# A change to a kernel

A Trainium2 kernel in Tile for eight cores. Each change is traced through the code before it is run; then its result is given, and at the end why.

## The inputs

From the reference program:

~~~python
D_MODEL = 1024
BATCH = 1
SEQ = 512
DEPTH = 2
HEAD_DIM = 64
EPS = 1e-6
N_BRANCH = 3
CONV_WIDTH = D_MODEL
CONV_KERNEL = 31
RET_HEADS = 4
RET_QK_DIM = D_MODEL // RET_HEADS
RET_V_DIM = 2 * RET_QK_DIM
RET_CHUNK = 128
RET_THETA = 10000.0
ATTN_HEADS = D_MODEL // HEAD_DIM
ATTN_KV_HEADS = 4
ATTN_WINDOW = 128
ATTN_BLOCK = 128
ROPE_THETA = 500000.0
ROPE_DIM = HEAD_DIM // 4
IN_SPLITS = (
    2 * CONV_WIDTH,
    CONV_WIDTH,
    RET_HEADS * RET_QK_DIM,
    RET_HEADS * RET_QK_DIM,
    RET_HEADS * RET_V_DIM,
    RET_HEADS * RET_V_DIM,
    ATTN_HEADS * HEAD_DIM,
    ATTN_KV_HEADS * HEAD_DIM,
    ATTN_KV_HEADS * HEAD_DIM,
    ATTN_HEADS * HEAD_DIM,
    N_BRANCH * D_MODEL,
)
IN_WIDTH = sum(IN_SPLITS)
kernel_name = 'hybrid_conv_retention_swa_encoder'
_drawn_inputs = setup_float32
def setup_float32(seed: int = 0) -> dict:
    key = jax.random.key(0)
    ks = jax.random.split(key, 18)
    nrm = jax.random.normal
    f32 = jnp.float32
    ret_base = jnp.log(-jnp.log1p(-(2.0 ** (-5.0 - jnp.arange(RET_HEADS, dtype=f32)))))
    return {
        'x': nrm(ks[0], (BATCH, SEQ, D_MODEL), f32),
        'norm_g': 1.0 + 0.02 * nrm(ks[1], (DEPTH, D_MODEL), f32),
        'w_in': nrm(ks[2], (DEPTH, D_MODEL, IN_WIDTH), f32) * D_MODEL ** -0.5,
        'b_gate': 0.1 * nrm(ks[3], (DEPTH, N_BRANCH * D_MODEL), f32),
        'conv_dw': nrm(ks[4], (DEPTH, CONV_KERNEL, CONV_WIDTH), f32) * CONV_KERNEL ** -0.5,
        'conv_b': 0.02 * nrm(ks[5], (DEPTH, CONV_WIDTH), f32),
        'conv_ln_g': 1.0 + 0.02 * nrm(ks[6], (DEPTH, CONV_WIDTH), f32),
        'conv_ln_b': 0.02 * nrm(ks[7], (DEPTH, CONV_WIDTH), f32),
        'ret_decay': ret_base + 0.05 * nrm(ks[8], (DEPTH, 2, RET_HEADS), f32),
        'q_norm_g': 1.0 + 0.02 * nrm(ks[9], (DEPTH, HEAD_DIM), f32),
        'k_norm_g': 1.0 + 0.02 * nrm(ks[10], (DEPTH, HEAD_DIM), f32),
        'attn_sink': 0.5 * nrm(ks[11], (DEPTH, ATTN_HEADS), f32),
        'w_conv_out': nrm(ks[12], (DEPTH, CONV_WIDTH, D_MODEL), f32) * CONV_WIDTH ** -0.5,
        'w_ret_out': nrm(ks[13], (DEPTH, RET_HEADS * RET_V_DIM, D_MODEL), f32) * (RET_HEADS * RET_V_DIM) ** -0.5,
        'w_attn_out': nrm(ks[14], (DEPTH, ATTN_HEADS * HEAD_DIM, D_MODEL), f32) * (ATTN_HEADS * HEAD_DIM) ** -0.5,
        'w_out': nrm(ks[15], (DEPTH, D_MODEL, D_MODEL), f32) * D_MODEL ** -0.5,
    }
def setup_float32(seed=0):
    import zlib
    import numpy as np
    out = dict(_drawn_inputs(seed))
    spreads = {}
    factors = {'b_gate': 2.757,
     'conv_b': 5.323,
     'conv_ln_g': 8.0,
     'conv_ln_b': 8.0,
     'q_norm_g': 8.0,
     'k_norm_g': 8.0,
     'attn_sink': 8.0}
    for name, (base, spread) in spreads.items():
        noise = np.random.default_rng([zlib.crc32(name.encode()), seed]).standard_normal(out[name].shape)
        drawn = base * np.exp(spread * noise) if base else spread * noise
        out[name] = __import__('jax').numpy.asarray(drawn.astype(out[name].dtype))
    for name, factor in factors.items():
        out[name] = (out[name] * factor).astype(out[name].dtype)
    return out
def setup_inputs():
    return {k: jnp.asarray(v).astype(jnp.bfloat16) for k, v in setup_float32(0).items()}
~~~

## The kernel

This version passes the check below. Parts that the changes do not touch are left out, as marked.

~~~python
import math
from contextlib import nullcontext
import numpy as np
import ml_dtypes
from concourse import mybir
import concourse.bass as bass
from concourse.kernels.custom_comms.operand import DstId, remote_transfer
from concourse.kernels.custom_comms.subchip_allgather import NODE, plan
from concourse.libnrt import PhysicalAddress
A = mybir.AluOpType
AF = mybir.ActivationFunctionType
AX = mybir.AxisListType
BF = mybir.dt.bfloat16
F32 = mybir.dt.float32
EPS = 1e-6
OFF = dict(a=0, b=1024, cg=2048, rq=3072, rk=4096, rv=5120, rg=7168, aq=9216, ak=10240, av=10496, ag=10752, gl=11776)
def input_shard_spec():
    return {}
def _consts():
    bf = ml_dtypes.bfloat16
    ident = np.eye(128, dtype=np.float32)
    pos = np.arange(512, dtype=np.float32)
# ... lines 23 to 42 left out
    i32 = np.tile(np.eye(32, dtype=np.float32), (4, 1))
    return dict(taps=taps.reshape(62, 288).astype(bf), i32=i32.astype(bf), ident=ident.astype(bf), rcs=np.stack([rcos, rsin], 1).astype(bf), arope=arope.astype(np.float32),
                mask=mask.astype(bf), wsel=w.reshape(8, 32))
def kernel(tc, ins, outs):
    nc = tc.nc
    out = outs[0]
    G = [list(range(8))]
    C = {k: nc.inline_tensor(v, name="tbl_" + k) for k, v in _consts().items()}
# ... lines 51 to 57 left out
    def pair_exchange(dst, src, tag):
        with tc.collective(replica_groups=G, shared_outs=[dst], sems=1, stream=tag) as cc:
            for arm in tc.SwitchCoreId([mybir.EngineType.Pool], n=arms):
                me = plan(2, arm.node_id_4 & 1)[arm.pa.phys]
                moves = []
                for w in me.writes:
                    pa = PhysicalAddress.from_phys(w.dst)
                    moves.append(remote_transfer(dst_ids=[DstId(rid=pa.rid, pnc=pa.pnc)], dma_engine_mask=w.engines,
                                                 remote_sem=cc.sems[0].sem, src=src, dst=dst[:, me.rank]))
                cc.remote_dma_fused(moves)
            return cc.wait_inc(cc.sems[0], 16, acquire=[dst]).ins
    def exchange(dst, src, tag, **pat):
        with tc.collective(replica_groups=G, shared_outs=[dst], sems=1, stream=tag) as cc:
            (recv,) = cc.sems
            inc = cc.remote_dma_broadcast_einops(dst, src, remote_sem=recv, **pat)
            sent = nc.cur_bb.bb.instructions[-1]
            cc.wait_inc(recv, inc, acquire=[dst])
        return sent
    with tc.sbuf_pool(name="const", bufs=1) as cp, tc.sbuf_pool(name="wgt", bufs=1) as wp, \
            tc.sbuf_pool(name="act", bufs=1) as ap, tc.sbuf_pool(name="tmp", bufs=2) as tp, \
            tc.psum_pool(name="mm", bufs=6) as mm, tc.psum_pool(name="tr", bufs=2) as tr, \
            tc.manual_schedule(engines={mybir.EngineType.PE, mybir.EngineType.SP}):
        warm = cp.tile([128, 1], F32, name="warm")
        nc.vector.memset(warm[:], 0.0)
        nc.scalar.activation(out=warm[:], in_=warm[:], func=AF.Sqrt)
        rels = ap.tile([128, 2, 896], F32, name="rels", tag="rall0")
        rel, relp = rels[:, 0, :], rels[:, 1, :]
        nc.gpsimd.iota(rel, pattern=[[1, 896]], base=-384, channel_multiplier=-1, allow_small_or_imprecise_dtypes=True)
        nc.vector.tensor_scalar(out=relp, in0=rel, scalar1=0.0, scalar2=None, op0=A.max)
        split = nc.vector.tensor_scalar(out=rel, in0=rel, scalar1=0.0, scalar2=None, op0=A.min).ins
        xt = ap.tile([128, 4, 1024], BF, name="xt", tag="call")
        ident = cp.tile([128, 128], BF, name="ident")
        ng = cp.tile([16, 128], BF, name="ng")
        V = cp.tile([72, 128], BF, name="V")
        own = bass.ds(pid * 128, 128)
        nc.scalar.dma_start(out=ident[:], in_=C["ident"][:, :])
        nc.scalar.dma_start(out=ng[:], in_=ins["norm_g"][:, :].rearrange("l (k p) -> (l k) p", p=128))
        for rb in range(2):
            (nc.sync if rb % 2 == 0 else nc.scalar).dma_start(out=xt[:, rb, :], in_=ins["x"][0, rb * 128:(rb + 1) * 128, :])
        rcs = cp.tile([128, 2, 512], BF, name="rcs")
        arope = cp.tile([128, 4, 32], F32, name="arope")
        qkg = cp.tile([128, 2, 2, 64], BF, name="qkg")
        i32 = cp.tile([128, 32], BF, name="i32")
        rdec = cp.tile([128, 2, 2], BF, name="rdec")
        sinkb = cp.tile([128, 2, 2], BF, name="sinkb")
        mask = cp.tile([128, 384], BF, name="mask")
        cbrow = cp.tile([128, 2, 128], BF, name="cbrow")
        wsel = cp.tile([128, 8, 4], F32, name="wsel")
        xo = ap.tile([64, 1024], BF, name="xo", tag="xo")
        nc.gpsimd.dma_start(out=rdec[:], in_=ins["ret_decay"][:, :, bass.ds(halfg, 1)].rearrange("l t o -> (l t) o").unsqueeze(0).to_broadcast([128, 4, 1]).rearrange("p (l t) o -> p l (t o)", l=2))
        nc.gpsimd.dma_start(out=sinkb[:], in_=ins["attn_sink"][:, bass.ds(pidg * 2, 2)].unsqueeze(0).to_broadcast([128, 2, 2]))
        nc.gpsimd.dma_start(out=qkg[:, :, 0, :], in_=ins["q_norm_g"][:, :].unsqueeze(0).to_broadcast([128, 2, 64]))
        nc.gpsimd.dma_start(out=qkg[:, :, 1, :], in_=ins["k_norm_g"][:, :].unsqueeze(0).to_broadcast([128, 2, 64]))
        nc.gpsimd.dma_start(out=i32[:], in_=C["i32"][:, :])
        shift = cp.tile([62, 4, 72], BF, name="shift")
        nc.gpsimd.dma_start(out=shift[:].rearrange("p j n -> p (j n)"), in_=C["taps"][:, :])
        nc.gpsimd.dma_start(out=arope[:], in_=C["arope"][:, :, :])
        nc.gpsimd.dma_start(out=cbrow[:], in_=ins["conv_b"][:, bass.ds(pidg * 128, 128)].unsqueeze(0).to_broadcast([128, 2, 128]))
        nc.gpsimd.dma_start(out=wsel[:].rearrange("p a b -> p (a b)"), in_=C["wsel"][bass.ds(pidg, 1), :].to_broadcast([128, 32]))
        for u in range(2):
            nc.gpsimd.dma_start(out=xo[32 * u:32 * u + 32, :], in_=ins["x"][0, bass.ds(pidg * 32 + 256 * u, 32), :])
        LNG = 62
        def seg(l, dst, off, width, sel):
            nc.sync.dma_start(out=dst, in_=ins["w_in"][l][:, bass.ds(sel * width + off, width)].rearrange("(k p) c -> p k c", p=128))
        def wtile(shape, name, after=None):
            t = wp.tile(shape, BF, name=name)
            if after is not None:
                nc.vector.tensor_copy(out=t[0:1, 0, 0:1], in_=after)
            return t
        def load_v(l, W, after=None):
            W["early"] = wtile([128, 8, 1024], "w_early", after)
            W["vqkv"] = W["early"][:, :, 0:512]
            seg(l, W["vqkv"][:, :, 0:256], OFF["rv"], 256, pid)
        def load_qkv(l, W):
            seg(l, W["vqkv"][:, :, 256:384], OFF["aq"], 128, pid)
            seg(l, W["vqkv"][:, :, 384:448], OFF["ak"], 64, half)
            seg(l, W["vqkv"][:, :, 448:512], OFF["av"], 64, half)
        def load_r(l, W, after=None):
            W["r"] = W["early"][:, :, 512:768]
            if after is not None:
                nc.vector.tensor_copy(out=W["r"][0:1, 0, 0:1], in_=after)
            nc.sync.dma_start(out=W["r"], in_=ins["w_in"][l][:, bass.ds(roff + OFF["rq"], 256)].rearrange("(k p) c -> p k c", p=128))
        def load_ba(l, W):
            W["b"], W["a"] = W["early"][:, :, 768:896], W["early"][:, :, 896:1024]
            seg(l, W["b"], OFF["b"], 128, pid)
            seg(l, W["a"], OFF["a"], 128, pid)
        LATE = dict(ag=(OFF["ag"], 128), cg=(OFF["cg"], 128), rg=(OFF["rg"], 256), gl0=(OFF["gl"], 128), gl1=(OFF["gl"] + 1024, 128), gl2=(OFF["gl"] + 2048, 128))
        OUTS = dict(attn=("w_attn_out", 8), conv=("w_conv_out", 8), ret=("w_ret_out", 16))
        def load(l, W, names, after=None):
            for n in names:
                if n in LATE:
                    W[n] = wtile([128, 8, LATE[n][1]], "w_" + n, after)
                    seg(l, W[n][:], *LATE[n], pid)
                elif n in OUTS:
                    W[n] = wtile([128, OUTS[n][1], 128], "wo_" + n, after)
                    nc.sync.dma_start(out=W[n][:], in_=ins[OUTS[n][0]][l, :, bass.ds(pid * 128, 128)].rearrange("(k p) c -> p k c", p=128))
                else:
                    W[n] = wtile([128, 8, 1024], "wo_out", after)
                    nc.sync.dma_start(out=W[n][:], in_=ins["w_out"][l].rearrange("(k p) c -> p k c", p=128))
                after = None
        W = {}
        load_v(0, W)
        for rb in range(2, 4):
            nc.sync.dma_start(out=xt[:, rb, :], in_=ins["x"][0, rb * 128:(rb + 1) * 128, :])
        load_r(0, W)
        nc.sync.dma_start(out=V[0:62, :], in_=ins["conv_dw"][:, :, :].rearrange("l k c -> (l k) c")[:, own])
        nc.sync.dma_start(out=V[62:64, :], in_=ins["conv_ln_g"][:, own])
        nc.sync.dma_start(out=V[64:66, :], in_=ins["conv_ln_b"][:, own])
        nc.sync.dma_start(out=V[66:72, :], in_=ins["b_gate"][:, :].rearrange("l (b d) -> (l b) d", b=3)[:, own])
        load_qkv(0, W)
        nc.sync.dma_start(out=rcs[:], in_=C["rcs"][:, :, :])
# ... lines 169 to 171 left out
        epsb = cp.tile([128, 1], F32, name="epsb")
        nc.vector.memset(epsb[:], EPS)
        onesm = cp.tile([128, 512], BF, name="onesm")
        nc.vector.memset(onesm[:], 1.0)
        def keep_clock(n):
            ps = mm.tile([128, 512], F32, name="mmp")
            for _ in range(n):
                nc.tensor.matmul(ps[:], onesm[:, 0:128], onesm[:], start=True, stop=True)
        keep_clock(4)
        def rsqrt(y, x, n, p=128):
            i = tp.tile([128, 32], mybir.dt.int32, name="rsi")
            t = tp.tile([128, 32], F32, name="rst")
            nc.vector.tensor_scalar(out=i[0:p, 0:n], in0=x.bitcast(mybir.dt.int32), scalar1=1, scalar2=None, op0=A.logical_shift_right)
            nc.vector.tensor_scalar(out=y.bitcast(mybir.dt.int32), in0=i[0:p, 0:n], scalar1=-1.0, scalar2=float(0x5f1ffff9), op0=A.mult, op1=A.add)
            for c, d in ((0.703952253, 0.703952253 * 2.38924456), (0.5, 1.5)):
                nc.vector.scalar_tensor_tensor(out=t[0:p, 0:n], in0=y, scalar=-c, in1=y, op0=A.mult, op1=A.mult)
                nc.vector.tensor_tensor(out=t[0:p, 0:n], in0=t[0:p, 0:n], in1=x, op=A.mult)
                nc.vector.scalar_tensor_tensor(out=y, in0=t[0:p, 0:n], scalar=d, in1=y, op0=A.add, op1=A.mult)
        gps = tr.tile([128, 2, 512], BF, name="trp")
        nc.tensor.transpose(gps[:, 0, 0:16], ng[:], ident[0:16, 0:16])
        VG = cp.tile([128, 16], F32, name="VG")
        with tc.issue_after(split):
            nc.vector.tensor_copy(out=VG[:], in_=gps[:, 0, 0:16])
        hT = ap.tile([128, 8, 512], BF, name="hT", tag="hT")
        ss0 = cp.tile([128, 4], F32, name="ss0")
        rs0 = cp.tile([128, 4], F32, name="rs0")
        keep_clock(7)
        last_root = None
        def square(rb):
            r1 = slice(rb, rb + 1)
            sq = tp.tile([128, 1024], BF, name="sq", tag="sq")
            if rb % 2 == 0:
                nc.scalar.activation(out=sq[:], in_=xt[:, rb, :], func=AF.Square, accum_out=ss0[:, r1])
            else:
                nc.vector.tensor_tensor_reduce(out=sq[:], in0=xt[:, rb, :], in1=xt[:, rb, :], scale=1.0, scalar=0.0, op0=A.mult, op1=A.add,
                                               accum_out=ss0[:, r1])
        raw = ap.tile([128, 8, 512], BF, name="raw", tag="aall")
        rsb = cp.tile([128, 512], BF, name="rsb")
        rows = [None] * 4
        rv = ap.tile([128, 4, 256], BF, name="rv")
        def turn(rb):
            ps = tr.tile([128, 2, 512], BF, name="trp")
            psv = ps[:].rearrange("p a (b r) -> p (a b) r", b=4)
            for k in range(8):
                nc.tensor.transpose(psv[:, k, :], xt[:, rb, k * 128:(k + 1) * 128], ident[:])
            rs_ = slice(rb * 128, (rb + 1) * 128)
            for k in range(4):
                nc.scalar.activation(out=raw[:, k, rs_], in_=psv[:, k, :], func=AF.Copy, scale=VG[:, k:k + 1])
            nc.vector.tensor_tensor(out=raw[:, 4:8, rs_], in0=psv[:, 4:8, :], in1=VG[:, 4:8].unsqueeze(2).to_broadcast([128, 4, 128]), op=A.mult)
        def root(rb):
            r1 = slice(rb, rb + 1)
            last = nc.scalar.activation(out=ss0[:, r1], in_=ss0[:, r1], func=AF.Sqrt, scale=1.0 / 1024, bias=epsb[:]).ins
            nc.vector.reciprocal(out=rs0[:, r1], in_=ss0[:, r1])
            dg = tp.tile([128, 128], BF, name="dg")
            nc.vector.tensor_scalar(out=dg[:], in0=ident[:], scalar1=rs0[:, r1], scalar2=None, op0=A.mult)
            return dg, last
        def row_v(W, rb):
            rows[rb] = mm.tile([128, 512], F32, name="mmp")
            for k in range(8):
                nc.tensor.matmul(rows[rb][:, 0:256], raw[:, k, rb * 128:(rb + 1) * 128], W["vqkv"][:, k, 0:256], start=(k == 0), stop=(k == 7))
            nc.scalar.activation(out=rv[:, rb, :], in_=rows[rb][:, 0:256], func=AF.Copy, scale=rs0[:, rb:rb + 1])
        def norm(rb, dg):
            rs_ = slice(rb * 128, (rb + 1) * 128)
            ps = mm.tile([128, 512], F32, name="mmp")
            nc.tensor.matmul(ps[:, 0:128], onesm[:, 0:128], dg[:], start=True, stop=True)
            nc.scalar.copy(out=rsb[:, rs_], in_=ps[:, 0:128])
            return nc.vector.tensor_tensor(out=hT[:, :, rs_], in0=raw[:, :, rs_], in1=rsb[:, rs_].unsqueeze(1).to_broadcast([128, 8, 128]), op=A.mult).ins
        turn(0)
        keep_clock(2)
        square(0)
        turn(1)
        square(1)
        dg0, _ = root(0)
        row_v(W, 0)
        turn(2)
        norm(0, dg0)
        square(2)
        dg1, _ = root(1)
        row_v(W, 1)
        turn(3)
        norm(1, dg1)
        square(3)
        dg2, _ = root(2)
        row_v(W, 2)
        norm(2, dg2)
        dg3, last_root = root(3)
        row_v(W, 3)
        last_xs = norm(3, dg3)
        VH = cp.tile([128, 10], F32, name="VH")
        def channel_vectors():
            vps = tr.tile([128, 2, 512], BF, name="trp")
            nc.tensor.transpose(vps[:, 0, 0:72], V[:, :], ident[0:72, 0:72])
            nc.vector.tensor_copy(out=VH[:, 0:4], in_=vps[:, 0, LNG:LNG + 4])
            nc.vector.tensor_scalar(out=VH[:, 4:10], in0=vps[:, 0, LNG + 4:72], scalar1=0.5, scalar2=None, op0=A.mult)
        def constants():
            K = {}
            K["qkgf"] = cp.tile([128, 2, 3, 64], F32, name="qkgf")
            for h in range(2):
                nc.vector.tensor_copy(out=K["qkgf"][:, :, h, :], in_=qkg[:, :, 0, :])
            nc.vector.tensor_scalar(out=K["qkgf"][:, :, 2, :], in0=qkg[:, :, 1, :], scalar1=-0.125, scalar2=None, op0=A.mult)
            K["sinkf"] = cp.tile([128, 2, 2], F32, name="sinkf")
            nc.vector.tensor_copy(out=K["sinkf"][:], in_=sinkb[:])
            K["nsink"] = cp.tile([128, 2, 2], F32, name="nsink")
            nc.vector.tensor_scalar(out=K["nsink"][:], in0=sinkb[:], scalar1=-1.0, scalar2=None, op0=A.mult)
            return K
        def make_bands():
            lg = cp.tile([128, 2, 2], F32, name="lg")
            nc.scalar.activation(out=lg[:], in_=rdec[:], func=AF.Exp)
            nlgf = cp.tile([128, 2], F32, name="nlgf")
            nc.vector.tensor_scalar(out=nlgf[:], in0=lg[:, :, 0], scalar1=-1.0, scalar2=None, op0=A.mult)
            m16 = cp.tile([128, 1], F32, name="m16")
            nc.gpsimd.memset(m16[:], -math.log(16.0))
            ex = ap.tile([128, 4, 896], BF, name="bandex", tag="rall1")
            def product(l):
                nc.scalar.activation(out=ex[:, 2 * l, :], in_=relp, func=AF.Exp, scale=nlgf[:, l:l + 1], bias=m16[:])
                nc.scalar.activation(out=ex[:, 2 * l + 1, :], in_=rel, func=AF.Exp, scale=lg[:, l, 1:2])
                bnd = cp.tile([128, 896], BF, name=f"band{l}")
                nc.gpsimd.tensor_tensor(out=bnd[:], in0=ex[:, 2 * l, :], in1=ex[:, 2 * l + 1, :], op=A.mult)
                return bnd
            return product
        def make_taps():
            ps = mm.tile([128, 512], F32, name="mmp")
            for j in range(4):
                for g in range(4):
                    nc.tensor.matmul(ps[32 * j:32 * j + 32, g * 72:(g + 1) * 72], V[0:62, 32 * g:32 * g + 32], shift[:, j, :], start=True, stop=True)
            Q = cp.tile([128, 4, 2, 9, 4], BF, name="tapQ")
            nc.scalar.copy(out=Q[:].rearrange("p g l m s -> p (g l m s)"), in_=ps[:, 0:288])
            return Q
        def new_diag(l, after=None):
            D = cp.tile([128, 4, 9, 128], BF, name=f"diag{l}", tag="diag")
            if after is not None:
                nc.vector.tensor_copy(out=D[0:1, :, 0, 0], in_=after)
            return D
        def fill_diag(l, D, Q, gs):
            for g in gs:
                nc.gpsimd.tensor_tensor(out=D[:, g].rearrange("p m (s c) -> p (m s) c", c=32),
                                        in0=Q[:, g, l].rearrange("p m s -> p (m s)").unsqueeze(2).to_broadcast([128, 36, 32]),
                                        in1=i32[:].unsqueeze(1).to_broadcast([128, 36, 32]), op=A.mult)
        V4 = cp.tile([128, 4, 136], BF, name="V4")
        nc.gpsimd.memset(V4[:], 0.0)
        with tc.issue_after(last_xs):
            K = constants()
        diag = []
        xT = None
        for l in range(2):
            def colproj(w, c0=0):
                ps = mm.tile([128, 512], F32, name="mmp")
                for k in range(8):
                    nc.tensor.matmul(ps[:], w[:, k, c0:c0 + 128], hT[:, k, :], start=(k == 0), stop=(k == 7))
                return ps
            if l == 1:
                rv = ap.tile([128, 4, 256], BF, name="rv")
            aqk = ap.tile([128, 4, 192], F32, name="aqk")
            av = ap.tile([128, 4, 64], BF, name="av")
            qn = ap.tile([128, 4, 256], BF, name="qn")
            qn4 = qn[:].rearrange("p b (h d) -> p b h d", d=64)
            av4 = aqk[:].rearrange("p b (h d) -> p b h d", d=64)
            def attn_norm(u):
                b = slice(2 * u, 2 * u + 2)
                sqk = tp.tile([128, 2, 192], F32, name="sqk")
                nc.vector.tensor_tensor(out=sqk[:], in0=aqk[:, b], in1=aqk[:, b], op=A.mult)
                sa = tp.tile([128, 6], F32, name="sa")
                nc.vector.tensor_reduce(out=sa[:], in_=sqk[:].rearrange("p b (h d) -> p (b h) d", d=64), op=A.add, axis=AX.X)
                nc.vector.tensor_scalar(out=sa[:], in0=sa[:], scalar1=1.0 / 64, scalar2=EPS, op0=A.mult, op1=A.add)
                ra = tp.tile([128, 6], F32, name="ra")
                rsqrt(ra[:], sa[:], 6)
                nc.vector.tensor_tensor(out=aqk[:, b], in0=aqk[:, b], in1=K["qkgf"][:, l].rearrange("p h d -> p (h d)").unsqueeze(1).to_broadcast([128, 2, 192]), op=A.mult)
                r1 = tp.tile([128, 2, 3, 16], F32, name="r1")
                r2 = tp.tile([128, 2, 3, 16], F32, name="r2")
                def rope(lo, hi):
                    return arope[:, b, lo:hi].unsqueeze(2).to_broadcast([128, 2, 3, hi - lo])
                def norm(w):
                    return ra[:].rearrange("p (b h) -> p b h", h=3).unsqueeze(3).to_broadcast([128, 2, 3, w])
                nc.vector.tensor_tensor(out=r1[:], in0=av4[:, b, :, 0:16], in1=rope(0, 16), op=A.mult)
                nc.vector.tensor_tensor(out=r2[:, :, :, 0:8], in0=av4[:, b, :, 8:16], in1=rope(16, 24), op=A.mult)
                nc.vector.tensor_tensor(out=r2[:, :, :, 8:16], in0=av4[:, b, :, 0:8], in1=rope(24, 32), op=A.mult)
                nc.vector.tensor_tensor(out=av4[:, b, :, 0:16], in0=r1[:], in1=r2[:], op=A.add)
                nc.vector.tensor_tensor(out=qn4[:, b, 0:3, :], in0=av4[:, b], in1=norm(64), op=A.mult)
                nc.scalar.copy(out=qn[:, b, 192:256], in_=qn[:, b, 128:192])
            rt = ap.tile([128, 2, 512], BF, name="rt")
            def ret_qk():
                p1 = colproj(W["r"], 0)
                p2 = colproj(W["r"], 128)
                q = tp.tile([128, 2, 512], BF, name="qraw")
                nc.scalar.copy(out=q[:, 0, :], in_=p1[:])
                nc.scalar.copy(out=q[:, 1, :], in_=p2[:])
                m1 = tp.tile([128, 2, 512], BF, name="m1", tag="sq")
                m2 = tp.tile([128, 2, 512], BF, name="m2", tag="xs")
                nc.vector.tensor_tensor(out=m1[:, 0, :], in0=q[:, 0, :], in1=rcs[:, 0, :], op=A.mult)
                nc.vector.tensor_tensor(out=m2[:, 1, :], in0=q[:, 0, :], in1=rcs[:, 1, :], op=A.mult)
                nc.vector.tensor_tensor(out=m1[:, 1, :], in0=q[:, 1, :], in1=rcs[:, 0, :], op=A.mult)
                nc.vector.tensor_tensor(out=m2[:, 0, :], in0=q[:, 1, :], in1=rcs[:, 1, :], op=A.mult)
                nc.vector.tensor_tensor(out=rt[:, 0, :], in0=m1[:, 0, :], in1=m2[:, 0, :], op=A.subtract)
                nc.vector.tensor_tensor(out=rt[:, 1, :], in0=m1[:, 1, :], in1=m2[:, 1, :], op=A.add)
            if l == 0:
                channel_vectors()
                Q = make_taps()
                diag.append(new_diag(0))
                fill_diag(0, diag[0], Q, range(2))
                ret_qk()
                with tc.issue_after(last_root):
                    band_product = make_bands()
                    band = [band_product(0)]
            for rb in range(4):
                rs_ = slice(rb * 128, (rb + 1) * 128)
                if l == 0:
                    ps, c0 = rows[rb], 256
                else:
                    ps, c0 = mm.tile([128, 512], F32, name="mmp"), 0
                for k in range(8):
                    nc.tensor.matmul(ps[:, c0:512], hT[:, k, rs_], W["vqkv"][:, k, c0:512], start=(k == 0), stop=(k == 7))
                nc.vector.tensor_copy(out=aqk[:, rb, :], in_=ps[:, 256:448])
                if l == 1:
# ... lines 385 to 390 left out
            qk = ap.tile([128, 2, 1024], BF, name="qk")
            arrival = pair_exchange(qk[:], rt[:].rearrange("p t f -> p (t f)"), f"q_{l}")
            load(l, W, ("out", "gl0", "gl1", "attn") + (("conv", "ret") if l == 0 else ()), after=rt[0:1, 1, 511:512])
            if l == 0:
                with tc.issue_after(arrival):
                    fill_diag(0, diag[0], Q, range(2, 4))
            pb = colproj(W["b"])
            tb = tp.tile([128, 512], BF, name="tanh")
            last_act = nc.scalar.activation(out=tb[:], in_=pb[:], func=AF.Tanh, scale=0.5).ins
            if l == 0:
                with tc.issue_after(last_act):
                    band.append(band_product(1))
            pa = colproj(W["a"])
            vd = tp.tile([128, 4, 128], BF, name="vd")
            nc.vector.scalar_tensor_tensor(out=vd[:].rearrange("p j t -> p t j"), in0=tb[:].rearrange("p (t j) -> p t j", j=4), scalar=1.0,
# ... lines 406 to 415 left out
            def silu(ps, name):
                g = ap.tile([128, 512], BF, name=name)
                with tc.issue_after(last_exp[0]), tc.issue_after(last_exp[1]):
                    nc.scalar.activation(out=g[:], in_=ps[:], func=AF.Silu)
                return g
            gl = {}
            def branch_gate(b):
                ps = colproj(W[f"gl{b}"])
                t = ap.tile([128, 512], BF, name=f"gl{b}")
                nc.scalar.activation(out=t[:], in_=ps[:], func=AF.Tanh, scale=0.5, bias=VH[:, 4 + 3 * l + b:5 + 3 * l + b])
                gl[b] = t
            nmx = tp.tile([128, 8], F32, name="nmx")
            sm = tp.tile([128, 8], F32, name="sm")
            es = tp.tile([128, 8], F32, name="es")
            rec = tp.tile([128, 8], F32, name="rec")
            pp = {}
            def window(nb):
                ks, ke = max(0, nb - 1) * 128, min(4, nb + 2) * 128
                return ks, ke - ks, ks - (nb - 1) * 128
            def scores(h, nb):
                c = h * 4 + nb
                ks, n, wo = window(nb)
                ps = mm.tile([128, 512], F32, name="mmp")
                nc.tensor.matmul(ps[:, 0:n], qkT[64 * h:64 * h + 64, 0, nb * 128:(nb + 1) * 128], qkT[64 * h:64 * h + 64, 1, ks:ks + n],
                                 start=True, stop=True)
                s = tp.tile([128, 384], F32, name="sc")
                nc.vector.tensor_tensor_reduce(out=s[:, 0:n], in0=ps[:, 0:n], in1=mask[:, wo:wo + n], scale=1.0,
                                               scalar=K["nsink"][:, l, h:h + 1], op0=A.add, op1=A.min, accum_out=nmx[:, c:c + 1])
                p = ap.tile([128, 384], BF, name=f"p{c}")
                last = nc.scalar.activation(out=p[:, 0:n], in_=s[:, 0:n], func=AF.Exp, scale=-1.0, bias=nmx[:, c:c + 1], accum_out=sm[:, c:c + 1]).ins
                pp[c] = p
                return last
            def softmax_sum(h):
                cs = slice(4 * h, 4 * h + 4)
                last = nc.scalar.activation(out=es[:, cs], in_=nmx[:, cs], func=AF.Exp, bias=K["sinkf"][:, l, h:h + 1]).ins
                nc.vector.tensor_tensor(out=sm[:, cs], in0=sm[:, cs], in1=es[:, cs], op=A.add)
                nc.vector.reciprocal(out=rec[:, cs], in_=sm[:, cs])
                return last
            sT = ap.tile([128, 4, 512], BF, name="sT", tag="sT")
            def ret_scores(jb):
                ps = mm.tile([128, 512], F32, name="mmp")
                for t in range(2):
                    nc.tensor.matmul(ps[:], qk[:, 1, t * 512 + jb * 128:t * 512 + (jb + 1) * 128], qk[:, 0, t * 512:(t + 1) * 512], start=(t == 0), stop=(t == 1))
                nc.vector.tensor_tensor(out=sT[:, jb, :], in0=ps[:], in1=band[l][:, 384 - jb * 128:896 - jb * 128], op=A.mult)
            for jb in range(2):
                ret_scores(jb)
            branch_gate(2)
            tps = tr.tile([128, 2, 512], BF, name="trp")
            for rb in range(4):
                nc.tensor.transpose(tps[:, 0, rb * 128:(rb + 1) * 128], qn[:, rb, 0:128], ident[:])
                nc.tensor.transpose(tps[:, 1, rb * 128:(rb + 1) * 128], qn[:, rb, 128:256], ident[:])
            qkT = ap.tile([128, 2, 512], BF, name="qkT")
            nc.scalar.copy(out=qkT[:], in_=tps[:]).ins
            for jb in range(2, 4):
                ret_scores(jb)
# ... lines 471 to 473 left out
            yb = tp.tile([128, 512], BF, name="yb", tag="vd")
            yps = mm.tile([128, 512], F32, name="mmp")
            for g in range(4):
                for m in range(9):
                    nc.tensor.matmul(yps[:, g * 128:(g + 1) * 128], diag[l][:, g, m, :], V4[:, g, m:m + 128], start=(m == 0), stop=(m == 8))
                if g % 2:
                    with tc.issue_after(sink0):
                        scores(1, g - 1)
                        last_p = scores(1, g)
# ... lines 483 to 485 left out
            stat = ap.tile([128, 4, 4], F32, name="stat")
            ytp = tr.tile([128, 2, 512], BF, name="trp")
            for g in range(4):
                nc.tensor.transpose(ytp[:, 0, g * 128:(g + 1) * 128], yb[:, g * 128:(g + 1) * 128], ident[:])
            yr = ap.tile([128, 4, 128], BF, name="yr")
            nc.vector.tensor_tensor(out=yr[:].rearrange("p s (g c) -> p g s c", g=4), in0=ytp[:, 0, :].rearrange("p (g s c) -> p g s c", g=4, s=4),
                                    in1=cbrow[:, l, :].rearrange("p (g c) -> p g c", g=4).unsqueeze(2).to_broadcast([128, 4, 4, 32]), op=A.add)
            for rb in range(4):
                bs = tp.tile([128, 6], F32, name="bs")
                nc.vector.bn_stats(out=bs[:], in_=yr[:, rb, :])
                nc.vector.bn_aggr(out=stat[:, rb, 0:2], in_=bs[:])
            ro = ap.tile([128, 4, 256], BF, name="ro")
            for b2 in range(2):
                ps = mm.tile([128, 512], F32, name="mmp")
                for r in range(2):
                    rb, c = 2 * b2 + r, slice(256 * r, 256 * r + 256)
                    for jb in range(4):
                        nc.tensor.matmul(ps[:, c], sT[:, jb, rb * 128:(rb + 1) * 128], rv[:, jb, :], start=(jb == 0), stop=(jb == 3))
                for r in range(2):
                    rb, c = 2 * b2 + r, slice(256 * r, 256 * r + 256)
                    bs = tp.tile([128, 6], F32, name="bs")
                    nc.vector.bn_stats(out=bs[:], in_=ps[:, c])
                    last_stat = nc.vector.bn_aggr(out=stat[:, rb, 2:4], in_=bs[:]).ins
                nc.scalar.copy(out=ro[:, 2 * b2:2 * b2 + 2, :].rearrange("p b v -> p (b v)"), in_=ps[:])
            sall = ap.tile([128, 8, 16], F32, name="sall")
# ... lines 511 to 520 left out
            def pv(h, nb):
                c = h * 4 + nb
                ks, n, _ = window(nb)
                pn = tp.tile([128, 384], BF, name="pn")
                nc.vector.tensor_scalar(out=pn[:, 0:n], in0=pp[c][:, 0:n], scalar1=rec[:, c:c + 1], scalar2=None, op0=A.mult)
                pps = tr.tile([128, 2, 512], BF, name="trp")
                for kb in range(n // 128):
                    nc.tensor.transpose(pps[:, 0, kb * 128:(kb + 1) * 128], pn[:, kb * 128:(kb + 1) * 128], ident[:])
                pt = tp.tile([128, 384], BF, name="pt")
                nc.scalar.copy(out=pt[:, 0:n], in_=pps[:, 0, 0:n])
                def mul():
                    for kb in range(n // 128):
                        nc.tensor.matmul(oT[64 * h:64 * h + 64, nb * 128:(nb + 1) * 128], av[:, ks // 128 + kb, :], pt[:, kb * 128:(kb + 1) * 128],
                                         start=(kb == 0), stop=(kb == n // 128 - 1), skip_group_check=True)
                return mul
            oT = mm.tile([128, 512], F32, name="mmp")
            prev, rgt = None, []
            def row_gate(ps, i, u=0):
                rb = 2 * u + i // 2
                for k in range(4 * (i % 2), 4 * (i % 2) + 4):
                    nc.tensor.matmul(ps[:, i // 2 * 256:i // 2 * 256 + 256], hT[:, k, rb * 128:(rb + 1) * 128], W["rg"][:, k, :], start=(k == 0), stop=(k == 7))
            for c in range(8):
                if c % 4 == 0:
                    rps_ = mm.tile([128, 512], F32, name="mmp")
                if c == 2:
                    sv = sall[:].rearrange("p r (b s) -> p r b s", s=4)
                    wv = wsel[:].unsqueeze(2).to_broadcast([128, 8, 4, 4])
                    t0 = tp.tile([128, 8, 4, 4], F32, name="cmb0")
                    mom = tp.tile([128, 4, 4], F32, name="mom")
                    first = nc.vector.tensor_tensor(out=t0[:], in0=sv, in1=wv, op=A.mult).ins
                    nc.vector.tensor_reduce(out=mom[:], in_=t0[:].rearrange("p r b s -> p b s r"), op=A.add, axis=AX.X)
                    sv2 = sall[:].rearrange("p r (b t s) -> p r (b t) s", t=2, s=2)
                    mom2 = mom[:].rearrange("p b (t s) -> p (b t) s", s=2)
                    dv = tp.tile([128, 8, 8], F32, name="cmb1")
# ... lines 555 to 559 left out
                    vs = tp.tile([128, 8], F32, name="vs")
                    nc.vector.tensor_reduce(out=vs[:], in_=dv[:].rearrange("p r c -> p c r"), op=A.add, axis=AX.X)
                    nc.vector.scalar_tensor_tensor(out=vs[:], in0=vs[:], scalar=EPS, in1=mom2[:, :, 1], op0=A.add, op1=A.add)
                    rstd = tp.tile([128, 8], F32, name="rstd")
                    rsqrt(rstd[:], vs[:], 8)
                    nmr = tp.tile([128, 8], F32, name="nmr")
                    first_free = nc.vector.scalar_tensor_tensor(out=nmr[:], in0=mom2[:, :, 0], scalar=-1.0, in1=rstd[:], op0=A.mult, op1=A.mult).ins
                with (tc.issue_after(first) if c >= 4 else nullcontext()):
                    nxt = pv(c // 4, c % 4)
                if c < 4:
                    for k in (2 * c, 2 * c + 1):
                        nc.tensor.matmul(rps_[:], W["ag"][:, k, :], hT[:, k, :], start=(k == 0), stop=(k == 7))
                else:
                    row_gate(rps_, c - 4)
# ... lines 574 to 580 left out
            aact = ap.tile([128, 512], BF, name="aact")
            nc.vector.tensor_tensor(out=aact[:], in0=oT[:], in1=agt[:], op=A.mult)
            aall = ap.tile([128, 8, 512], BF, name="aall", tag="aall")
            exchange(aall[:], aact[:], f"a_{l}", repeat="R p f -> S p R f")
            cps = tr.tile([128, 2, 512], BF, name="trp")
            for rb in range(4):
                yn = ap.tile([128, 128], BF, name=f"yn{rb}")
                nc.vector.tensor_scalar(out=yn[:], in0=yr[:, rb, :], scalar1=mom[:, rb, 0:1], scalar2=rstd[:, 2 * rb:2 * rb + 1],
                                        op0=A.subtract, op1=A.mult)
                nc.tensor.transpose(cps[:, 0, rb * 128:(rb + 1) * 128], yn[:], ident[:])
            lng, lnb = VH[:, l:l + 1], VH[:, 2 + l:3 + l]
            cu = tp.tile([128, 512], BF, name="cu")
            with tc.issue_after(last_exp[0]), tc.issue_after(last_exp[1]):
                nc.scalar.activation(out=cu[:], in_=cps[:, 0, :], func=AF.Silu, scale=lng, bias=lnb)
            cgt = silu(colproj(W["cg"]), "cgt")
            cact = ap.tile([128, 512], BF, name="cact")
            nc.vector.tensor_tensor(out=cact[:].rearrange("p (t s) -> p s t", s=4), in0=cu[:].rearrange("p (s t) -> p s t", s=4),
                                    in1=cgt[:].rearrange("p (t s) -> p s t", s=4), op=A.mult)
            call = ap.tile([128, 8, 512], BF, name="call", tag="call")
            sent_c = exchange(call[:], cact[:], f"c_{l}", repeat="R p f -> S p R f")
            rall = [ap.tile([128, 8, 512], BF, name=f"rall{u}", tag=f"rall{u}") for u in range(2)]
            for u in range(2):
                rps = tr.tile([128, 2, 512], BF, name="trp")
                for r in range(2):
                    rb = 2 * u + r
                    rn = ap.tile([128, 256], BF, name=f"rn{rb}")
# ... lines 607 to 612 left out
                    for t in range(2):
                        nc.tensor.transpose(rps[:, 0, t * 256 + r * 128:t * 256 + (r + 1) * 128], rn[:, t * 128:(t + 1) * 128], ident[:])
                ract = ap.tile([128, 512], BF, name=f"ract{u}")
                (nc.vector.tensor_copy if u == 0 else nc.scalar.copy)(out=ract[:], in_=rps[:, 0, :])
                with tc.issue_after(sent_c):
                    exchange(rall[u][:], ract[:], f"r{u}_{l}", repeat="R p f -> S p R f")
                if u == 0:
                    rps_ = mm.tile([128, 512], F32, name="mmp")
# ... lines 621 to 625 left out
            if l == 0:
                xps = tr.tile([128, 2, 512], BF, name="trp")
                for k in range(8):
                    nc.tensor.transpose(xps[:, 0, k * 64:(k + 1) * 64], xo[:, k * 128:(k + 1) * 128], ident[0:64, 0:64])
                xT = ap.tile([128, 2, 8, 32], BF, name="xT0")
                nc.scalar.copy(out=xT[:].rearrange("p u k r -> p k u r"), in_=xps[:, 0, :].rearrange("p (k u r) -> p k u r", u=2, r=32))
                xn = ap.tile([128, 2, 8, 32], F32, name="xT1")
                hn = ap.tile([128, 8, 512], BF, name="hT2", tag="hT")
            def proj(w, src, kk, g, name, u):
                us = slice(256 * u, 256 * u + 256)
                ps = mm.tile([128, 512], F32, name="mmp")
                for k in range(kk):
                    nc.tensor.matmul(ps[:, 0:256], w[:, k, :], src(k), start=(k == 0), stop=(k == kk - 1))
                m = tp.tile([128, 256], BF, name=name)
                nc.vector.scalar_tensor_tensor(out=m[:], in0=g[:, us], scalar=1.0, in1=ps[:, 0:256], op0=A.add, op1=A.mult)
                return m
            def merge_ac(u):
                us = slice(256 * u, 256 * u + 256)
                ma = proj(W["attn"], lambda k: aall[:, k, us], 8, gl[2], "mga", u)
                mc = proj(W["conv"], lambda k: call[:, k, us], 8, gl[0], "mgc", u)
                nc.vector.tensor_tensor(out=ma[:], in0=ma[:], in1=mc[:], op=A.add)
                return ma
            def merge(u, ma):
                mr = proj(W["ret"], lambda k: rall[u][:, k // 2, (k % 2) * 256:(k % 2) * 256 + 256], 16, gl[1], "mgr", u)
                mg = ap.tile([128, 256], BF, name=f"mg{u}")
                nc.vector.tensor_tensor(out=mg[:], in0=ma[:], in1=mr[:], op=A.add)
                mrow = ap.tile([128, 8, 32], BF, name=f"mrow{u}")
                exchange(mrow[:], mg[:].rearrange("p (s f) -> p s f", s=8), f"m{u}_{l}", rearrange="R p S f -> S p R f")
                return mrow, mg
            def out_mm(u, mrow, split=8, between={}):
                ops = []
                for c in range(8):
                    if c in between:
                        between[c](ops)
                    if c % split == 0:
                        ops.append(mm.tile([128, 512], F32, name="mmp"))
                    for k in range(8):
                        nc.tensor.matmul(ops[-1][:, c % split * 32:(c % split + 1) * 32], W["out"][:, k, c * 128:(c + 1) * 128], mrow[:, k, :], start=(k == 0), stop=(k == 7))
                return ops
            def next_h(u, ops):
                xu = xn[:, u].rearrange("p k c -> p (k c)")
                nc.vector.scalar_tensor_tensor(out=xu, in0=ops[:, 0:256], scalar=0.5, in1=xT[:, u].rearrange("p k c -> p (k c)"), op0=A.mult, op1=A.add)
                sq = tp.tile([128, 256], BF, name="sqx")
                nc.scalar.activation(out=sq[:], in_=xu, func=AF.Square)
                xg = tp.tile([128, 8, 32], F32, name="xg", tag="xs")
                nc.vector.tensor_tensor(out=xg[:], in0=xn[:, u], in1=VG[:, 8:16].unsqueeze(2).to_broadcast([128, 8, 32]), op=A.mult)
                def rest():
                    if u == 1:
                        keep_clock(4)
                    sps = mm.tile([128, 512], F32, name="mmp")
                    for k in range(8):
                        nc.tensor.matmul(sps[:, 0:32], onesm[:, 0:128], sq[:, k * 32:(k + 1) * 32], start=(k == 0), stop=(k == 7))
                    ms = tp.tile([128, 32], F32, name="ms1")
                    nc.scalar.activation(out=ms[:], in_=sps[:, 0:32], func=AF.Sqrt, scale=1.0 / 1024, bias=epsb[:])
                    if u == 1:
                        nc.scalar.activation(out=warm[0:1], in_=ms[0:1, 0:1], func=AF.Exp)
                    rs = tp.tile([128, 32], F32, name="rs1")
                    nc.vector.reciprocal(out=rs[:], in_=ms[:])
                    hm = ap.tile([128, 8, 32], BF, name=f"hm{u}")
# ... lines 685 to 687 left out
            def finish(u):
                us = slice(32 * u, 32 * u + 32)
                xb = [tp.tile([128, 128], BF, name=f"xb{t}") for t in range(2)]
                def add(t, ops, at):
                    nc.vector.scalar_tensor_tensor(out=xb[t][:], in0=ops[:, at:at + 128], scalar=0.5,
                                                   in1=xT[:, u, 4 * t:4 * t + 4].rearrange("p k c -> p (k c)"), op0=A.mult, op1=A.add)
                def turn(t):
                    fps = tr.tile([128, 2, 512], BF, name="trp")
                    for k in range(4):
                        nc.tensor.transpose(fps[0:32, 0, k * 128:(k + 1) * 128], xb[t][:, k * 32:(k + 1) * 32], ident[:])
                    (nc.scalar.copy if t == 0 else nc.vector.tensor_copy)(out=xf[us, t, :], in_=fps[0:32, 0, :])
                def send(t):
                    turn(t)
                    cs = slice(512 * t, 512 * t + 512)
                    return exchange(fin[us, :, cs], xf[us, t, :], f"f{u}{t}_{l}", repeat="R p f -> S p R f")
                def store(t, eng):
                    cs = slice(512 * t, 512 * t + 512)
                    eng.dma_start(out=out[0, 256 * u:256 * u + 256, cs].rearrange("(r p) d -> p r d", p=32), in_=fin[us, :, cs])
                return add, send, store
            if l == 1:
                xf = ap.tile([64, 2, 512], BF, name="xf", tag="xo")
                fin = wp.tile([64, 8, 1024], BF, name="fin", tag="w_early")
# ... lines 710 to 731 left out
            if l == 0:
                hT = hn
                W = Wn
# ... lines 735 to 737 left out
~~~

## The check

Each version is built for the chip and then run in the instruction-level simulator with its race detector on. The run must end, and the outputs must be finite and agree with the reference within bounds. A version can fail by a data race, a semaphore race, a deadlock, NaN or inf, wrong values, a read of memory that it has not written, or a refusal by the build. The simulator fills memory that was never written with NaN and refuses most reads of bytes that still belong to an earlier tile. Tile gives a tile its slot at its first write; tiles of one tag take their slots in the order in which the code first writes them, while other ready work may be reordered; a deadlock over slots is found when the kernel is built.

## Change 1, to the kernel above

~~~diff
--- before.py
+++ after.py
@@ -191,7 +191,7 @@
         nc.tensor.transpose(gps[:, 0, 0:16], ng[:], ident[0:16, 0:16])
         VG = cp.tile([128, 16], F32, name="VG")
         with tc.issue_after(split):
-            nc.vector.tensor_copy(out=VG[:], in_=gps[:, 0, 0:16])
+            first_copy = nc.vector.tensor_copy(out=VG[:], in_=gps[:, 0, 0:16]).ins
         hT = ap.tile([128, 8, 512], BF, name="hT", tag="hT")
         ss0 = cp.tile([128, 4], F32, name="ss0")
         rs0 = cp.tile([128, 4], F32, name="rs0")
@@ -200,7 +200,7 @@
         def square(rb):
             r1 = slice(rb, rb + 1)
             sq = tp.tile([128, 1024], BF, name="sq", tag="sq")
-            if rb % 2 == 0:
+            if rb in (0, 3):
                 nc.scalar.activation(out=sq[:], in_=xt[:, rb, :], func=AF.Square, accum_out=ss0[:, r1])
             else:
                 nc.vector.tensor_tensor_reduce(out=sq[:], in0=xt[:, rb, :], in1=xt[:, rb, :], scale=1.0, scalar=0.0, op0=A.mult, op1=A.add,
@@ -236,27 +236,28 @@
             nc.tensor.matmul(ps[:, 0:128], onesm[:, 0:128], dg[:], start=True, stop=True)
             nc.scalar.copy(out=rsb[:, rs_], in_=ps[:, 0:128])
             return nc.vector.tensor_tensor(out=hT[:, :, rs_], in0=raw[:, :, rs_], in1=rsb[:, rs_].unsqueeze(1).to_broadcast([128, 8, 128]), op=A.mult).ins
-        turn(0)
-        keep_clock(2)
-        square(0)
-        turn(1)
-        square(1)
-        dg0, _ = root(0)
-        row_v(W, 0)
-        turn(2)
-        norm(0, dg0)
-        square(2)
-        dg1, _ = root(1)
-        row_v(W, 1)
-        turn(3)
-        norm(1, dg1)
-        square(3)
-        dg2, _ = root(2)
-        row_v(W, 2)
-        norm(2, dg2)
-        dg3, last_root = root(3)
-        row_v(W, 3)
-        last_xs = norm(3, dg3)
+        with tc.issue_after(first_copy), tc.manual_schedule(engines={mybir.EngineType.DVE, mybir.EngineType.Activation}):
+            square(0)
+            turn(0)
+            keep_clock(2)
+            dg0, _ = root(0)
+            turn(1)
+            square(1)
+            row_v(W, 0)
+            norm(0, dg0)
+            dg1, _ = root(1)
+            turn(2)
+            row_v(W, 1)
+            norm(1, dg1)
+            square(2)
+            turn(3)
+            row_v(W, 2)
+            square(3)
+            dg2, _ = root(2)
+            norm(2, dg2)
+            row_v(W, 3)
+            dg3, last_root = root(3)
+            last_xs = norm(3, dg3)
         VH = cp.tile([128, 10], F32, name="VH")
         def channel_vectors():
             vps = tr.tile([128, 2, 512], BF, name="trp")
@@ -350,8 +351,12 @@
                 nc.scalar.copy(out=qn[:, b, 192:256], in_=qn[:, b, 128:192])
             rt = ap.tile([128, 2, 512], BF, name="rt")
             def ret_qk():
-                p1 = colproj(W["r"], 0)
-                p2 = colproj(W["r"], 128)
+                p1, p2 = (mm.tile([128, 512], F32, name="mmp") for _ in range(2))
+                for u in range(2):
+                    us = slice(256 * u, 256 * u + 256)
+                    for ps, c0 in ((p1, 0), (p2, 128)):
+                        for k in range(8):
+                            nc.tensor.matmul(ps[:, us], W["r"][:, k, c0:c0 + 128], hT[:, k, us], start=(k == 0), stop=(k == 7))
                 q = tp.tile([128, 2, 512], BF, name="qraw")
                 nc.scalar.copy(out=q[:, 0, :], in_=p1[:])
                 nc.scalar.copy(out=q[:, 1, :], in_=p2[:])
~~~

### Trace

1. The diff, in order.
 - Hunk 1 names the instruction that evacuates `gps` into `VG` as `first_copy`.
 - Hunk 2 moves `square(3)` from VectorE to ScalarE (`rb in (0, 3)`). It touches tag `sq` and column 3 of `ss0`.
 - Hunk 3 wraps the opening section in `tc.issue_after(first_copy)` and a nested `tc.manual_schedule` for DVE and Activation. It reorders `square`, `turn`, `root`, `row_v` and `norm`, which touch `xt`, `raw`, `ss0`, `rs0`, `rsb`, `hT`, `rv`, tags `sq` and `dg`, and PSUM tags `trp` and `mmp`.
 - Hunk 4 splits the two projections of `ret_qk` into 256-column halves of two banks, `p1` and `p2`.

2. Hunk 1. `.ins` is taken from the `tensor_copy` just as `split` takes it from a `tensor_scalar`. The copy itself is the same: `VG` 16 columns from `gps[:, 0, 0:16]`. `first_copy` is assigned once, before the block that uses it. Closed.

3. Hunk 2. Can the ScalarE form serve row block 3? `activation(... func=AF.Square, accum_out=ss0[:, r1])` writes `sq` as [128, 1024] and a [128, 1] sum. The tile is bf16 in SBUF, `xt[:, 3, :]` is loaded by SP, and the other arm computes the same sum of squares. Block 2 now takes the `tensor_tensor_reduce` arm, which blocks 1 and 3 used. Both write `ss0` in F32, one column each. Legal on both engines.

4. Hunk 3, slots. Tag `sq` has two slots; squares come in the order 0, 1, 2, 3, and each `sq` has no later reader, so a slot frees when its writer ends. `dg` has two slots: `dg0` is read by `norm(0)` before `root(1)`, `dg1` by `norm(1)` before `root(2)`, and `dg2` by `norm(2)` before `root(3)`. At most one is live.

5. Slots of `mmp`, six banks. `keep_clock(2)` takes one and frees it when its matmuls end. `rows[0]` to `rows[3]` stay live until the row loop of layer 0, which writes columns 256:512 of each. Each `norm` takes one more, freed by the copy to `rsb`. The peak is four rows plus one `norm` bank, 5 of 6. Afterwards `make_taps` takes one and frees it through `nc.scalar.copy`, then `p1` and `p2` make 6 of 6, both freed by the `qraw` copies. No slot cycle arises.

6. Slots of `trp`, two. `gps` is freed by `first_copy`. `turn(0)` to `turn(3)` each free theirs through four ScalarE activations and one VectorE multiply that are written in the same call. With manual order on DVE and Activation, could two queues wait on each other? In-order queues close a cycle only if an instruction depends on one written later; the dependencies recorded are on earlier accesses. The edge of `issue_after(first_copy)` reaches only VectorE instructions, all of them later than `first_copy`. No cycle is shown.

7. Hunk 3, data for block 0. The order is `square(0)`, `turn(0)`, `keep_clock(2)`, `root(0)`, `turn(1)`, `square(1)`, `row_v(W, 0)`. `root(0)` runs `Sqrt` on `ss0[:, 0:1]`, written by `square(0)`, then `reciprocal(out=rs0[:, 0:1])`. `row_v(W, 0)` reads `raw` columns 0:128 (from `turn(0)`) and `scale=rs0[:, 0:1]`. Every byte has an earlier writer. `norm(0, dg0)` follows and reads `raw` and `rsb` for the same block. Closed.

8. Block 1. `root(1)` comes after `square(1)` and before `row_v(W, 1)`. `turn(1)` precedes both. `rs0[:, 1:2]` is written before `row_v(W, 1)` reads it, and `norm(1, dg1)` follows. Closed.

9. Block 2. The written order is `square(2)`, `turn(3)`, `row_v(W, 2)`, `square(3)`, `dg2, _ = root(2)`, `norm(2, dg2)`. `row_v(W, 2)` ends with `nc.scalar.activation(out=rv[:, rb, :], in_=rows[rb][:, 0:256], func=AF.Copy, scale=rs0[:, rb:rb + 1])`. Who writes `rs0[:, 2:3]` before this? The only printed writer of `rs0` is `reciprocal(out=rs0[:, r1], ...)` in `root`, and `root(2)` stands two calls later. In the version before, `dg2, _ = root(2)` stood ahead of `row_v(W, 2)`.

10. Could the scheduler repair that order? Dependencies come from the access history in written order: the activation reads `rs0[:, 2:3]` and the `reciprocal` writes it afterwards, so the edge is write after read and holds the reciprocal back until the activation is done. ScalarE's queue is also in written order here, and `root(2)`'s `Sqrt`, which feeds the reciprocal, sits behind the activation on it. So the activation reads column 2 unwritten on every schedule.

11. Can the bytes be valid by another route? `rs0` is `cp.tile([128, 4], F32, name="rs0")` in a pool with one buffer; no memset of it is printed, and the left-out lines 169 to 171 stand before its declaration. Columns 0 and 1 are written by then, so the tile has its slot, but columns 2 and 3 hold nothing the kernel stored. The Trainium skill's ScalarE page says the scale may be a per-partition pointer operand applied as `func(scale * in + bias)`, so the whole of `rv[:, 2, :]` would be built from the missing value.

12. Block 3. `row_v(W, 3)` precedes `dg3, last_root = root(3)`, so `rs0[:, 3:4]` is read unwritten in the same way. `norm(2, dg2)` and `norm(3, dg3)` stand after their roots, so `hT` is sound; only `rv` is touched.

13. Hunk 4. For `u = 0` both banks get columns 0:256, then `u = 1` columns 256:512. `p1`'s second group opens with `start=True`, which by the PSUM page clears the bits of the whole bank but not the data. The first group of `p1` is complete by then (k = 7), so its values stay. Columns `c0` 0:128 and 128:256 of `W["r"]` match the old calls, and `hT[:, k, us]` covers 512 columns in two trips. Closed.

14. Weighing. The hoisted `row_v(W, 2)` is certain on every schedule and comes first, with `row_v(W, 3)` as the same fault. What is met first is a read of never-written columns of `rs0`. Expected: failure by a read of unwritten memory, with a NaN report as the nearest alternative label.

Verdict before the run: it reads memory that it has not written, or goes out of bounds (chance of passing: 2 in 100).

### Result

The version read memory that it had not written, or went out of bounds.

~~~text
concourse.bass_interp.WorkerFailure: Worker process crashed during simulation: 1 (exit code 1), 2 (exit code 1), 3 (exit code 1), 4 (exit code 1), 5 (exit code 1), 6 (exit code 1), 7 (exit code 1), 8 (exit code 1)
Worker 1 raised RuntimeError: Attempt to read data for sbuf tensor rs0_194 (id: 33) accessed memory that's uninitialized
(The other workers' errors are in this exception's `raised`, and on stderr.)
~~~

## Trying a fix

Steps 9 to 12 found this fault. The message's sbuf tensor `rs0_194` is the tile `rs0`; columns 2 and 3 are read as `scale` by `row_v(W, 2)` and `row_v(W, 3)` before `root(2)` and `root(3)` write them. Each root must stand ahead of its row's evacuation.

~~~diff
--- before.py
+++ after.py
@@ -252,10 +252,10 @@
             square(2)
             turn(3)
+            dg2, _ = root(2)
             row_v(W, 2)
             square(3)
-            dg2, _ = root(2)
             norm(2, dg2)
+            dg3, last_root = root(3)
             row_v(W, 3)
-            dg3, last_root = root(3)
             last_xs = norm(3, dg3)
         VH = cp.tile([128, 10], F32, name="VH")
~~~

Columns 2 and 3 of `rs0` now have a writer ahead of each reader: `square(2)`, `root(2)`, `row_v(W, 2)`, then `square(3)`, `root(3)`, `row_v(W, 3)`. Tag `dg` still holds at most one live tile, and four rows plus one `norm` bank make 5 of 6 in `mmp`. The remaining risk is the nested `tc.manual_schedule` with `tc.issue_after(first_copy)`, whose handling the failed run passed at build but not through to the outputs. Chance of passing: 88 in 100.

The patched version passed the check.

The pass confirms that `root(2)` and `root(3)` ahead of `row_v(W, 2)` and `row_v(W, 3)` cure the fault; the patched version was not run on a chip. TensorE's and VectorE's written orders stay as the change set them. On ScalarE each evacuation now waits for its root, and `square(3)` follows `root(2)`'s `Sqrt`. Moving the two `row_v` calls down, past their roots, would also serve. No hunk was tested alone.

## Why change 1 failed

The deciding rule is that a tile's column read as a `scale` operand needs an earlier writer in the written order, since the tracked dependencies hold a later write behind the read. It comes from the code and the message. Before the change `root(2)` and `root(3)` preceded `row_v(W, 2)` and `row_v(W, 3)`, which protected the scale reads. A chip would be harmed (not run): `rv[:, 2, :]` and `rv[:, 3, :]` would be scaled by leftover SBUF bytes.

The trace in hindsight. Steps 9 and 10 decided it, and they hold. The first result bears out step 11, that no other source fills the bytes; its closing of lines 169 to 171 by their place before the declaration of `rs0` rests on no guess. Step 12 found the same slip in column 3. Step 1 leaves out that hunk 2 also moves `square(2)` from ScalarE to VectorE, which touches column 2 of `ss0`; step 3 has it. The patched version has neither, since each root now stands ahead of its `row_v`, and its pass leaves no later fault hidden from this check.

To carry over. When calls are reordered around a helper that reads bytes it does not write, such as a scale column, list for each block which call writes those bytes and check that it is written before the helper. Tile orders a later write behind the read; it does not move the writer ahead.
